# A change to a kernel

A Trainium2 kernel in raw Bass for eight cores. Each change is traced through the code before it is run; then its result is given, and at the end why.

## The inputs

From the reference program:

~~~python
D_MODEL = 2048
BATCH = 4
SEQ = 2048
DEPTH = 2
DEC_BATCH = 32
DEC_SEQ = 1
PAST_LEN = 16384
MIX_WIDTH = D_MODEL
ATTN_WIDTH = MIX_WIDTH // 2
GM_WIDTH = MIX_WIDTH - ATTN_WIDTH
HEAD_DIM = 64
N_HEADS = ATTN_WIDTH // HEAD_DIM
N_KV_HEADS = N_HEADS // 4
GQA_GROUP = N_HEADS // N_KV_HEADS
WINDOW = 128
ROPE_THETA = 10000.0
CHUNK = 128
GM_HEADS = 8
GM_HD = GM_WIDTH // GM_HEADS
D_FF = 11 * D_MODEL // 4
CONV_W = 3
KV_WIDTH = N_KV_HEADS * HEAD_DIM
IN_COLS = ATTN_WIDTH + 2 * KV_WIDTH + 2 * GM_WIDTH
EPS = 1e-6
NEG = -1e30
def setup_inputs(seed: int = 0) -> dict:
    key = jax.random.key(seed)
    ks = jax.random.split(key, 24)
    nrm = lambda k, shape, s: jax.random.normal(k, shape, dtype=jnp.float32) * s
    D = D_MODEL
    return {
        "x_prompt": nrm(ks[0], (BATCH, SEQ, D), 1.0),
        "x_sample": nrm(ks[1], (DEC_BATCH, DEC_SEQ, D), 1.0),
        "cache_k": nrm(ks[2], (DEPTH, DEC_BATCH, WINDOW, N_KV_HEADS, HEAD_DIM), 1.0),
        "cache_v": nrm(ks[3], (DEPTH, DEC_BATCH, WINDOW, N_KV_HEADS, HEAD_DIM), 1.0),
        "state_conv": nrm(ks[4], (DEPTH, DEC_BATCH, CONV_W - 1, D_FF), 1.0),
        "c_prompt": nrm(ks[5], (BATCH, D), 1.0),
        "c_sample": nrm(ks[6], (DEC_BATCH, D), 1.0),
        "w_ada": nrm(ks[7], (DEPTH, D, 6 * D), 0.3 * D ** -0.5),
        "b_ada": nrm(ks[8], (DEPTH, 6 * D), 0.02),
        "g_norm1": 1.0 + nrm(ks[9], (DEPTH, D), 0.02),
        "g_norm2": 1.0 + nrm(ks[10], (DEPTH, D), 0.02),
        "w_in": nrm(ks[11], (DEPTH, D, IN_COLS), D ** -0.5),
        "gm_gain": 1.0 + nrm(ks[12], (DEPTH, GM_WIDTH), 0.02),
        "gm_ws": nrm(ks[13], (DEPTH, GM_HEADS, CHUNK, CHUNK), CHUNK ** -0.5),
        "gm_bs": 1.0 + nrm(ks[14], (DEPTH, GM_HEADS, CHUNK), 0.02),
        "sinks": nrm(ks[15], (DEPTH, N_HEADS), 1.0),
        "w_out": nrm(ks[16], (DEPTH, MIX_WIDTH, D), MIX_WIDTH ** -0.5),
        "w_gate": nrm(ks[17], (DEPTH, D, D_FF), D ** -0.5),
        "w_up": nrm(ks[18], (DEPTH, D, D_FF), D ** -0.5),
        "conv_w": nrm(ks[19], (DEPTH, CONV_W, D_FF), CONV_W ** -0.5),
        "conv_b": nrm(ks[20], (DEPTH, D_FF), 0.02),
        "w_down": nrm(ks[21], (DEPTH, D_FF, D), D_FF ** -0.5),
        "g_final": 1.0 + nrm(ks[22], (D,), 0.02),
    }
~~~

## The kernel

This version passes the check below. Parts that the changes do not touch are left out, as marked.

~~~python
import contextlib
import numpy as np
import concourse.bass as bass
import concourse.mybir as mybir
from concourse.bass_utils import run_bass_kernel_spmd
F32 = mybir.dt.float32
BF16 = mybir.dt.bfloat16
AF = mybir.ActivationFunctionType
ALU = mybir.AluOpType
AX = mybir.AxisListType
D = 2048
NCH = 16
DFF = 5632
NFF = 44
SG = 4
C0 = 124
X0 = 252
PC = 1408
HW = PC - C0 + SG
XW = PC - X0 + SG
# ... lines 21 to 27 left out
ROW = XW * 4
LAYER = [dict(kb=1, qb=2, o0=252, n0=252, f0=254, cut=[252, 640, 1026, 1412], fcut=[254, 640, 1026, 1412]),
         dict(kb=2, qb=3, o0=382, n0=382, f0=384, cut=[382, 727, 1070, 1412], fcut=[384, 727, 1070, 1412])]
def pairs(cut):
    return list(zip(cut[:-1], cut[1:]))
TABLE = [("cT", 80), ("b", 192), ("g", 80), ("cw", 264), ("cb", 88), ("sk", 32), ("skr", 4), ("w00", 16), ("flag", 1),
         ("cos", 13 * 32), ("sin", 13 * 32), ("nsin", 13 * 32)]
TAB = {}
_o = 0
for _n, _w in TABLE:
    TAB[_n] = (_o, _w)
    _o += _w
TABW = _o
TABLE_B = [("ident", 128), ("ones", 128), ("mean", 128), ("mask", 512), ("smask", 136), ("tri", 128), ("bs", 256)]
TABB = {}
_o = 0
for _n, _w in TABLE_B:
    TABB[_n] = (_o, _w)
# ... lines 46 to 52 stand in the diff
        nq, ng = 12 - LAYER[l]["qb"], 12 - LAYER[l]["kb"]
        out += [("kv", l, 0)]
        for t in range(2 * nq + 4):
            if t in (0, nq):
# ... lines 57 to 63 stand in the diff
            if l == 0 and t in ADA_STEPS:
                out += [("ada", 0, 16 + ADA_STEPS.index(t))]
        out += [("u", l, 1), ("u", l, 2)]
        out += [("ada", 0, j) for j in (32, 33)] if l == 0 else []
        out += [("u", l, 3)]
        out += [("ada", 0, j) for j in (34, 35)] if l == 0 else []
        for j in range(4):
            out += [("oa", l, j)]
            out += [("ada", 0, 36 + j)] if l == 0 else []
        out += [("og", l, j) for j in range(4)]
        for fc in range(NFF):
            out += [("gu", l, fc)]
            if 4 <= fc < NFF - 4 and fc % 2 == 0:
                out += [("dn", l, fc // 4 - 1, (fc % 4) // 2)]
            out += [("ada", l, j) for j in ada_late(fc)]
            if l == 0:
                out += [("ada", 1, j) for j in ada_beside(fc)]
# ... lines 81 to 90 left out
SLABS = slab_list()
SLAB = {k: s for s, k in enumerate(SLABS)}
class Counts:
# ... lines 94 to 96 left out
    def sem(self, name):
        if name not in self.handle:
            self.handle[name] = self.es.enter_context(self.nc.semaphore(name))
            self.n[name] = 0
        return self.handle[name]
    def up(self, name, key=None, by=1):
        sem = self.sem(name)
        self.n[name] += by
        self.now[name, key] = self.n[name]
        return sem, by
    def at(self, name, key=None):
        sem = self.sem(name)
        return sem, (self.noted[name, key] if self.noted is not None else 1)
def slab_homes(noted):
    home, before, when = [], [], {}
    inside = [None] * (NS + 2 * FAR)
    for s, key in enumerate(SLABS):
        l, homes = int(s >= SLAB["kv", 1, 0]), range(NS)
# ... lines 115 to 120 left out
        if SLAB["gu", l, 0] <= s < SLAB["dn", l, 9, 0]:
            homes = range(NS + FAR)
        elif SLAB["kv", l, 0] <= s < SLAB["u", l, 0]:
            homes = list(range(NS)) + [NS + FAR, NS + FAR + 1]
        if noted is None:
            q = s % NS
        else:
            q = min(homes, key=lambda i: -1 if inside[i] is None else noted["order", when.get(inside[i], inside[i])])
        home.append(q)
        before.append(inside[q])
        inside[q] = s
    return home, before
def emit(nc, es, noted):
    def din(name, shape):
        return nc.dram_tensor(name, list(shape), F32, kind="ExternalInput").ap()
    def dout(name, shape):
        return nc.dram_tensor(name, list(shape), F32, kind="ExternalOutput").ap()
    w_all = din("w_all", [len(SLABS), 128, 4096])
    x0_d = din("x0", [128, NCH, X0 - C0])
    x_d = din("x", [128, NCH, XW])
# ... lines 141 to 158 left out
    x_keep = nc.dram_tensor("x_keep", [128, NCH, XW], F32, kind="Internal").ap()
    T = Counts(nc, es, noted)
    up, at = T.up, T.at
    pe, act, dve, pool, sp = nc.tensor, nc.scalar, nc.vector, nc.gpsimd, nc.sync
    def sb(name, shape, dt=F32):
        return es.enter_context(nc.sbuf_tensor(name, list(shape), dt))
    x_at = -(-nc.sbuf_base // 32) * 32
    xT = sb("xT", [128, NCH, XW])
    hT = sb("hT", [128, NCH, HW], BF16)
    ring = [sb("ring%d" % i, [128, 4096], BF16) for i in range(NS)]
# ... lines 169 to 178 left out
    def place(name, off, shape, dt=F32):
        return nc.alloc_sbuf_tensor_at(name, list(shape), dt, offset=stage0 + off)
    ring += [place("far%d" % i, 22432 + 8192 * i, [128, 4096], BF16) for i in range(FAR)]
    def place_away(name, off, shape, dt=F32):
        size = int(np.prod(shape[1:])) * (4 if dt == F32 else 2)
        assert off + size <= NCH * ROW, off + size
        return nc.alloc_sbuf_tensor_at(name, list(shape), dt, offset=x_at + off)
    ring += [place_away("away%d" % i, 8192 * i, [128, 4096], BF16) for i in range(FAR)]
    def tab(name, a=0, b=None):
        o, w = TAB[name]
        return table[:, o + a:o + (w if b is None else b)]
    def tabb(name, a=0, b=None):
        o, w = TABB[name]
        return tableb[:, o + a:o + (w if b is None else b)]
# ... lines 193 to 198 left out
    at_bank = {}
    def nxt():
        b = turn[0]
        turn[0] = (b + 1) % around[0]
        return b
    home, before = slab_homes(noted)
    nth = [1 + home[:s].count(home[s]) for s in range(len(SLABS))]
    finished = [0]
    def done(s, name, key):
        T.now["order", s] = finished[0]
        T.now["done", s] = (name, key)
        finished[0] += 1
    def pool_slab(s):
        if before[s] in [("far", 0), ("far", 1)]:
            nm = (before[s][1], 1)
# ... lines 214 to 220 stand in the diff
                pool.wait_ge(*at(part))
        elif before[s] is not None:
            pool.wait_ge(*(at(*noted["done", before[s]]) if noted is not None else at("ada_mm", 0)))
        pool.dma_start(out=ring[home[s]][:, :], in_=w_all[s]).then_inc(T.sem("slab%d_in" % home[s]), 16)
    def all_kept(engine):
        for part in ("x_kept0", "x_kept1", "x_kept2"):
            engine.wait_ge(*at(part))
        engine.wait_ge(*at("x_kept3", 3))
    def pe_slab(s):
        pe.wait_ge(T.sem("slab%d_in" % home[s]), 16 * nth[s])
    def slab(s, k):
        return ring[home[s]][:, :].rearrange("p (k n) -> p k n", k=k)
    hc = lambda g: g - C0
    xc = lambda g: g - X0
    def pe_ada(l, j):
        s = SLAB["ada", l, j]
        b = nxt()
        at_bank["ada", l, j] = b
        pe_slab(s)
        pe.wait_ge(*at(*busy[b]))
        v = slab(s, 16)
# ... lines 242 to 248 left out
    def dve_ada(l, j):
        b = at_bank["ada", l, j]
# ... lines 251 to 254 left out
                          op=ALU.add).then_inc(*up("ada_add", (l, j)))
    def dve_gain(l, pi):
        off = 16 if pi == 0 else 64
        for j in range(0, 16) if pi == 0 else range(24, 40):
            dve.wait_ge(*at("ada_add", (l, j)))
        dve.scalar_tensor_tensor(out=A5[:, 2 * l + pi, :, :], in0=modT[:, l, off:off + 16, :], scalar=1.0,
                                 in1=tab("g", (2 * pi + l) * 16, (2 * pi + l) * 16 + 16).unsqueeze(2).to_broadcast(
                                     [128, 16, 5]), op0=ALU.add, op1=ALU.mult).then_inc(*up("gain5", (l, pi)))
    NO = REGION - 24960
    sq = [place("sq%d" % i, NO + 3136 * i, [128, 4, 392], BF16) for i in range(2)]
    tn = [place("tn%d" % i, NO + 6272 + 6208 * i, [128, 4, 388]) for i in range(2)]
    rs = [place("rs%d" % i, NO + 18688 + 1568 * i, [128, 392]) for i in range(4)]
    x0 = place("x0", 0, [128, NCH, 128])
    TILES = {(0, 0): [(C0, X0)] + pairs(LAYER[0]["cut"]), (0, 1): pairs(LAYER[0]["cut"]), (1, 0): pairs(LAYER[0]["cut"]),
             (1, 1): pairs(LAYER[1]["cut"]), (2, 0): pairs(LAYER[1]["fcut"])}
# ... lines 270 to 276 stand in the diff
    def x_cols(nm, n, c4):
        a, b = TILES[nm][n]
        if a < X0:
            return x0[:, 4 * c4:4 * c4 + 4, :]
        return xT[:, 4 * c4:4 * c4 + 4, xc(a):xc(b)]
    def norm_act_square(nm, n, c4, ready):
        a, b = TILES[nm][n]
        for name, key in ready:
            act.wait_ge(*at(name, key))
        old = prior(nm, n, 2 - c4)
        if old:
            act.wait_ge(*at("nrm_mm", old))
        act.activation(out=sq[c4 % 2][:, :, 0:b - a], in_=x_cols(nm, n, c4), func=AF.Square).then_inc(
            *up("nrm_sq", (nm, n, c4)))
    def norm_pe_mean(nm, n, c4):
        a, b = TILES[nm][n]
        if c4 == 0:
            at_bank["nrm", nm, n] = 7
            pe.wait_ge(*at(*busy[7]))
        pe.wait_ge(*at("nrm_sq", (nm, n, c4)))
        for j in range(4):
            ins = pe.matmul(bank[7][:, 0:b - a], mean, sq[c4 % 2][:, j, 0:b - a], start=(c4 == 0 and j == 0),
                            stop=(c4 == 3 and j == 3))
        ins.then_inc(*up("nrm_mm", (nm, n, c4)))
        busy[7] = ("nrm_sqrt", (nm, n))
    def norm_act_root(nm, n):
        a, b = TILES[nm][n]
        act.wait_ge(*at("nrm_mm", (nm, n, 3)))
        act.activation(out=rs[n][:, 0:b - a], in_=bank[at_bank["nrm", nm, n]][:, 0:b - a], func=AF.Sqrt,
                       bias=eps[:, 0:1]).then_inc(*up("nrm_sqrt", (nm, n)))
    def norm_dve_root(nm, n):
        a, b = TILES[nm][n]
        dve.wait_ge(*at("nrm_sqrt", (nm, n)))
        dve.reciprocal(out=rs[n][:, 0:b - a], in_=rs[n][:, 0:b - a]).then_inc(*up("nrm_rs", (nm, n)))
    def norm_dve_step(nm, n, c4, h_free):
        l, pi = nm
        a, b = TILES[nm][n]
        w, last = b - a, b == PC + SG
        sh = 0 if pi == 0 else 48
        p = w - SG if last else w
        if c4 == 0:
            dve.wait_ge(*at("nrm_rs", (nm, n)))
            dve.wait_ge(*at(*h_free))
# ... lines 320 to 326 stand in the diff
                          op=ALU.mult).then_inc(*up("nrm_t", (nm, n, c4)))
        if last:
            dve.wait_ge(*at("nrm_t", (nm, n, c4)))
            ch = 4 * c4 + 3
            dve.tensor_scalar(out=hT[:, ch, hc(a):hc(a) + p], in0=t[:, 3, 0:p], scalar1=A5[:, 2 * l + pi, ch, 0:1],
                              scalar2=modT[:, l, sh + ch, 0:1], op0=ALU.mult, op1=ALU.add)
            dve.tensor_tensor(out=t[:, :, p:w], in0=t[:, :, p:w], in1=A5[:, 2 * l + pi, 4 * c4:4 * c4 + 4, 1:5],
                              op=ALU.mult).then_inc(*up("nrm_ts", (nm, c4)))
            dve.wait_ge(*at("nrm_ts", (nm, c4)))
            dve.tensor_tensor(out=hT[:, 4 * c4:4 * c4 + 4, hc(PC):hc(PC) + SG], in0=t[:, :, p:w],
                              in1=modT[:, l, sh + 4 * c4:sh + 4 * c4 + 4, 1:5], op=ALU.add).then_inc(
                *up("h_dve", (nm, n, c4)))
    def norm_dve_flag(nm):
        dve.wait_ge(*at("h_act", (nm, 0, 3)))
        dve.tensor_scalar(out=hT[:, :, hc(382):hc(384)], in0=hT[:, :, hc(382):hc(384)], scalar1=tab("flag"),
                          scalar2=None, op0=ALU.mult).then_inc(*up("h_flag", nm))
    def norm_act_step(nm, n, c4, h_free):
        l, pi = nm
        a, b = TILES[nm][n]
        last = b == PC + SG
# ... lines 347 to 353 stand in the diff
            ch = 4 * c4 + j
            ins = act.activation(out=hT[:, ch, hc(a):hc(a) + p], in_=tn[c4 % 2][:, j, 0:p], func=AF.Identity,
                                 bias=modT[:, l, sh + ch, 0:1], scale=A5[:, 2 * l + pi, ch, 0:1])
        ins.then_inc(*up("h_act", (nm, n, c4)))
    def beside_pe(nm, k):
        if k:
            norm_pe_mean(nm, (k - 1) // 4, (k - 1) % 4)
    def beside_act(nm, k, ready, step):
        n, j = divmod(k, 4)
        if k < 12:
            norm_act_square(nm, n, j, ready)
        if n and j == 0:
            norm_act_root(nm, n - 1)
        if n == 3:
            for c4 in range(4):
# ... lines 369 to 372 left out
    def beside_dve(nm, k, step):
        n, j = divmod(k, 4)
        if n == 3:
            norm_dve_root(nm, 2)
            for c4 in range(4):
                step(2, c4)
        elif n and j:
            if j == 1:
                norm_dve_root(nm, n - 1)
            for c4 in ((0,), (1, 2), (3,))[j - 1]:
                step(n - 1, c4)
        elif n == 2 and nm[1] == 1:
            norm_dve_flag(nm)
    def pe_h(nm, n):
        pe.wait_ge(*at("h_act", (nm, n, 3)))
        if nm == (0, 0) or n == len(TILES[nm]) - 1:
            pe.wait_ge(*at("h_dve", (nm, n, 3)))
        if nm[1] == 1 and n == 0:
            pe.wait_ge(*at("h_flag", nm))
    def tile_of(nm, g):
# ... lines 393 to 407 stand in the diff
            if n == 0:
                act.wait_ge(*at("x_in%d" % c4))
            if i >= 2:
                act.wait_ge(*at("nrm_mm", (nm, turns[i - 2][1], turns[i - 2][0])))
            act.activation(out=sq[i % 2][:, :, 0:b - a], in_=x_cols(nm, n, c4), func=AF.Square).then_inc(
                *up("nrm_sq", (nm, n, c4)))
        def pe_mean(i):
            c4, n = turns[i]
            a, b = TILES[nm][n]
            q = 4 + n
            pe.wait_ge(*at("nrm_sq", (nm, n, c4)))
            for j in range(4):
                ins = pe.matmul(bank[q][:, 0:b - a], mean, sq[i % 2][:, j, 0:b - a], start=(c4 == 0 and j == 0),
                                stop=(c4 == 3 and j == 3))
            ins.then_inc(*up("nrm_mm", (nm, n, c4)))
            at_bank["nrm", nm, n] = q
            busy[q] = ("nrm_sqrt", (nm, n))
        def dve_pair(k):
            ch, last = 2 * k, k == 7
            dve.wait_ge(*at("ada_add", (0, k)))
            dve.scalar_tensor_tensor(out=A5[:, 0, ch:ch + 2, :], in0=modT[:, 0, 16 + ch:18 + ch, :], scalar=1.0,
                                     in1=tab("g", ch, ch + 2).unsqueeze(2).to_broadcast([128, 2, 5]), op0=ALU.add,
                                     op1=ALU.mult).then_inc(*up("gain2", k))
            for n in range(nt):
                a, b = TILES[nm][n]
                w, end = b - a, b == PC + SG
                p = w - SG if end else w
                i = nt * k + n
# ... lines 436 to 439 left out
                src = x0[:, ch:ch + 2, :] if a < X0 else xT[:, ch:ch + 2, xc(a):xc(b)]
                if k == 0:
                    dve.wait_ge(*at("nrm_rs", (nm, n)))
                dve.tensor_tensor(out=t[:, 0:2, 0:w], in0=src, in1=rs[n][:, 0:w].unsqueeze(1).to_broadcast([128, 2, w]),
                                  op=ALU.mult).then_inc(*up("nrm_t", (nm, n, k)))
                dve.wait_ge(*at("nrm_t", (nm, n, k)))
                if n == 0:
                    dve.wait_ge(*at("gain2", k))
                ins = dve.tensor_scalar(out=hT[:, ch + 1, hc(a):hc(a) + p], in0=t[:, 1, 0:p], scalar1=A5[:, 0, ch + 1, 0:1],
                                        scalar2=modT[:, 0, ch + 1, 0:1], op0=ALU.mult, op1=ALU.add)
                if end:
# ... lines 451 to 453 left out
                    ins = dve.tensor_tensor(out=hT[:, ch:ch + 2, hc(PC):hc(PC) + SG], in0=t[:, 0:2, p:w],
                                            in1=modT[:, 0, ch:ch + 2, 1:5], op=ALU.add)
                ins.then_inc(*up("h_dve", mark(i)))
        def act_pair(k):
            ch = 2 * k
            act.wait_ge(*at("gain2", k))
            for n in range(nt):
                a, b = TILES[nm][n]
                p = b - a - SG if b == PC + SG else b - a
                i = nt * k + n
                act.wait_ge(*at("nrm_t", (nm, n, k)))
                act.activation(out=hT[:, ch, hc(a):hc(a) + p], in_=tn[i % 2][:, 0, 0:p], func=AF.Identity,
                               bias=modT[:, 0, ch, 0:1], scale=A5[:, 0, ch, 0:1]).then_inc(*up("h_act", mark(i)))
        def mark(i):
            k, n = divmod(i, nt)
            return (nm, n, 3) if k == 7 else (nm, n, ("pair", k))
        def pe_side():
# ... lines 471 to 473 left out
            for k, j in enumerate(FIRST):
                pe_ada(0, j)
                if k < 4:
                    for n in range(nt):
                        pe_mean(nt * k + n)
            around[0] = 8
        def act_side():
# ... lines 481 to 484 left out
            for i in range(4 * nt):
                act_square(i)
            for n in range(nt):
                norm_act_root(nm, n)
            for k in range(8):
                act_pair(k)
        def dve_side():
# ... lines 492 to 497 left out
            for j in FIRST[:FREE]:
                dve_ada(0, j)
            for n in range(nt):
                norm_dve_root(nm, n)
            for k in range(8):
                for j in FIRST[max(2 * k, FREE):2 * k + 2]:
                    dve_ada(0, j)
                dve_pair(k)
        def pool_side():
            pool.dma_start(out=tableb[:, :], in_=tableb_d).then_inc(*up("tableb_in", None, 16))
            for j in FIRST:
                pool_slab(SLAB["ada", 0, j])
# ... lines 510 to 512 left out
    def mixing_memory(l):
        kb0 = LAYER[l]["kb"]
        groups = list(range(kb0, 11)) + ["s"]
        NG = len(groups)
        WX = PC + SG - LAYER[l]["o0"]
# ... lines 518 to 524 left out
        M.update(KT=mem("KT1", [128, 2, (11 - kb0) * 128], BF16), ksm=mem("ksm1", [128, 2, 8], BF16),
                 V=mem("V1", [128, 11 - kb0, 128], BF16), Vsm=mem("Vsm1", [128, 128], BF16),
                 P=[mem("Pr%d" % i, [128, 4, 256], BF16) for i in range(2)],
                 PT=[mem("PT%d" % i, [128, 8, 128], BF16) for i in range(2)])
        M["rows0"] = off[0] // ROW
        M.update(ggf=mem("ggf", [128, 1024]), ggs=mem("ggs", [SG, 1024]), gain=mem("gain_t", [128, 1024]))
        M["rows1"] = off[0] // ROW
        M.update(wm=mem("wm", [128, 8, 128], BF16), junk=mem("junk", [128, 512], BF16), ssq=mem("ssq", [128, NG, 2]),
                 rstd=mem("rstd", [128, NG, 2]), wsd=mem("wsd", [SG, 8, SG], BF16),
                 Gall=mem("Gall", [128, 8, NG, 128], BF16))
# ... lines 535 to 544 left out
    def pe_gate_unit(l, h, ti):
        s = SLAB["u", l, h // 2]
        a, z = pairs(LAYER[l]["cut"])[ti]
        if h % 2 == 0 and ti == 0:
            pe_slab(s)
        v = slab(s, 16)
# ... lines 551 to 559 left out
    def act_gate_unit(l, h, ti, A):
        a, z = pairs(LAYER[l]["cut"])[ti]
# ... lines 562 to 565 left out
    def attention(l):
        nm = (l, 0)
# ... lines 568 to 571 left out
        kvs = list(range(kb0, 11)) + ["small"]
        qs = list(range(qb0, 11)) + ["small"]
        nq = len(qs)
        WX = PC + SG - o0
# ... lines 576 to 593 left out
        hsq = mem("hsq", [128, NCH, 8], BF16)
        Qz = mem("Qz", [64, 2, 160], BF16)
        Qe = mem("Qe", [64, 2, 32], BF16)
        Ps = mem("Ps", [64, 136], BF16)
        PTs = mem("PTs", [128, 64], BF16)
        PTx = mem("PTx", [8, 64], BF16)
        st = [mem("st%d" % i, [128, 7, 4]) for i in range(3)]
        qb = [mem("qb%d" % i, [128, 512], BF16) for i in range(2)]
        qT = mem("qT", [128, 4, 128], BF16)
        spare = mem("spare", [128, 2])
        kf, ks_, vf, vs_ = [mem("st_" + c, [128, 128]) for c in ("kf", "ks", "vf", "vs")]
        assert offs[0] <= ACTA, offs[0]
        actA = place("actA_%d" % l, ACTA, [128, 8, WX], BF16)
        ac = lambda g: g - o0
        steps = 2 * nq + 4
# ... lines 609 to 615 stand in the diff
            return (p, n - 1) if n else (p - 1, nq - 2) if p else None
        def rope_index(kind, b):
            if b != "small":
                return b - 1
            return 10 + l + (1 if kind == "q" else 0)
        def rows(b):
            return 8 if b == "small" else 128
        def kb_last(n):
            return max(k for k in range(len(kvs)) if k % KB == n % KB)
        def pe_kv(p, n):
            s = SLAB["kv", l, p]
            b = kvs[n]
            R = rows(b)
            q = nxt()
            at_bank["kv", p, n] = q
            if p == 0 and b != "small":
                pe_h(nm, tile_of(nm, 128 * b + 128))
            pe.wait_ge(*at(*busy[q]))
            v = slab(s, 16)
            if p == 0 and b == "small":
                pe.wait_ge(*at("h_small", l))
            cols = (lambda c: hsk[:, c, :]) if b == "small" else (lambda c: hT[:, c, hc(128 * b):hc(128 * b + 128)])
            for c in range(NCH):
                ins = pe.matmul(bank[q][0:R, 0:256], cols(c), v[:, c, :], start=(c == 0), stop=(c == NCH - 1))
            ins.then_inc(*up("kv_mm", (l, p, n)))
            done(s, "kv_mm", (l, p, n))
            busy[q] = ("v_copy", (l, p, n))
        def pe_ktr(p, n):
            b = kvs[n]
            R = rows(b)
            q = nxt()
            at_bank["ktr", p, n] = q
            pe.wait_ge(*at("k_rope", (l, p, n)))
            pe.wait_ge(*at(*busy[q]))
            for i in range(2):
                for par in range(2):
                    ins = pe.transpose(out=bankb[q][64 * par:64 * par + 64, i * 128:i * 128 + R],
                                       in_=kb[n % KB][0:R, i * 64:(i + 1) * 64], identity=ident[0:R, 0:R])
            ins.then_inc(*up("k_tr", (l, p, n)))
            busy[q] = ("k_T", (l, p, n))
        def pe_q(p, n):
# ... lines 657 to 662 left out
            for half in range(2):
                s = SLAB["q", l, p, half]
                if n == 0:
                    pe_slab(s)
                v = slab(s, 8)
# ... lines 668 to 694 left out
        def pe_scores(p, n):
            pe.wait_ge(*at("q_Ts" if qs[n] == "small" else "q_T", (l, p, n)))
            if qs[n] == "small":
                q = nxt()
                at_bank["s", p, n, 0] = q
                pe.wait_ge(*at("k_T", (l, p, len(kvs) - 1)))
                pe.wait_ge(*at("v_copy", (l, p, len(kvs) - 1)))
# ... lines 702 to 783 left out
        def pe_gv(ps, n):
# ... lines 785 to 789 left out
            g0 = hc(PC) if b == "s" else hc(128 * b)
            for half in range(2):
                s = SLAB["gv", l, ps, half]
                if n == 0:
                    pe_slab(s)
                v = slab(s, 8)
# ... lines 796 to 799 left out
                    done(s, "gv_mm", (l, ps, n))
            ins.then_inc(*up("gv_mm", (l, ps, n)))
            busy[q] = ("gv_gelu", (l, ps, n))
        def pe_side():
            around[0], turn[0] = 6, 0
            pe_slab(SLAB["kv", l, 0])
            early = 2 if l else 0
            if early:
                for t in range(6):
                    pe_kv(0, t)
                for t in range(early):
                    pe_q(0, t)
                for t in range(len(kvs)):
                    pe_ktr(0, t)
# ... lines 814 to 822 stand in the diff
                if inside(t - 2):
                    pe_qtr(*pn(t - 2))
                if early <= t and inside(t):
                    pe_q(*pn(t))
                if gv_at(t):
# ... lines 828 to 839 stand in the diff
                    pe_ptr(*pn(t - 3))
                if ada_at(t):
                    pe_ada(0, ada_at(t))
                if inside(t - 2):
                    pe_scores(*pn(t - 2))
            around[0] = 8
        def act_table(func):
            k = 0 if func == AF.Exp else 1
            act.activation(out=spare[:, k:k + 1], in_=eps[:, 0:1], func=func)
        def act_exp(p, n):
            if qs[n] == "small":
                q = at_bank["s", p, n, 0]
                s = st[2]
                act.wait_ge(*at("nm", (l, p, n, 1)))
                if p:
# ... lines 855 to 898 left out
        def act_o(p, n):
# ... lines 900 to 903 left out
            if b == "small":
# ... lines 905 to 907 left out
                act.activation(out=actA[:, 4 * p:4 * p + 4, ac(PC):ac(PC) + SG], in_=src[:, :, 4:8],
# ... lines 909 to 912 left out
        def act_kv(p, n):
            b = kvs[n]
            R = rows(b)
            q = at_bank["kv", p, n]
            act.wait_ge(*at("k_rope", (l, p, n)))
            dst = Vsm[p][0:8, :] if b == "small" else V[p][:, b - kb0, :]
            if l and p and n == 0:
                all_kept(act)
            if b in (10, "small"):
                f = vf if b == 10 else vs_
                if p:
                    act.wait_ge(*at("kv_out", (l, 0)))
                act.activation(out=f[0:R, :], in_=bank[q][0:R, 128:256], func=AF.Copy).then_inc(*up("v_f32", (l, p, n)))
            act.activation(out=dst, in_=bank[q][0:R, 128:256], func=AF.Copy).then_inc(*up("v_copy", (l, p, n)))
        def act_kT(p, n):
            b = kvs[n]
            R = rows(b)
            q = at_bank["ktr", p, n]
            act.wait_ge(*at("k_tr", (l, p, n)))
            dst = ksm[p][:, :, :] if b == "small" else KT[p][:, :, (b - kb0) * 128:(b - kb0 + 1) * 128]
            act.activation(out=dst, in_=bankb[q][:, 0:256].rearrange("p (i n) -> p i n", i=2)[:, :, 0:R],
                           func=AF.Copy).then_inc(*up("k_T", (l, p, n)))
        def act_gelu(ps, n):
            R = SG if M["groups"][n] == "s" else 128
            act.wait_ge(*at("gv_mm", (l, ps, n)))
            if l and n == ps == 0:
                all_kept(act)
            src = bank[at_bank["gv", ps, n]][0:R, :]
            if M["groups"][n] not in (10, "s"):
                src = src.rearrange("p (h c) -> p h c", h=4)
            act.activation(out=M["gelu"](ps, n), in_=src, func=AF.Gelu_apprx_tanh).then_inc(*up("gv_gelu", (l, ps, n)))
# ... lines 944 to 955 stand in the diff
                    act_qT(*pn(t - 2))
                if inside(t - 3):
                    act_exp(*pn(t - 3))
                    if gv_at(t) or u_at(t):
                        act_table(AF.Gelu_apprx_tanh)
                if gv_at(t):
# ... lines 962 to 971 stand in the diff
                    act_pT(*pn(t - 3))
        last_rope = []
        def dve_rope(key, src, dst, nh, R, ri):
            if last_rope:
                dve.wait_ge(*at(*last_rope[-1]))
            x = src.rearrange("p (h a f) -> p h a f", h=nh, a=2)
            cb = tab("cos", ri * 32, ri * 32 + 32)[0:R, :].unsqueeze(1).to_broadcast([R, 2 * nh, 32])
            sn = tab("sin", ri * 32, ri * 32 + 32)[0:R, :].unsqueeze(1).to_broadcast([R, nh, 32])
            ns = tab("nsin", ri * 32, ri * 32 + 32)[0:R, :].unsqueeze(1).to_broadcast([R, nh, 32])
            a = ta[0:R, 0:64 * nh]
            b = tb[0:R, 0:64 * nh].rearrange("p (h a f) -> p h a f", h=nh, a=2)
            dve.tensor_tensor(out=a.rearrange("p (g f) -> p g f", f=32), in0=src.rearrange("p (g f) -> p g f", f=32),
                              in1=cb, op=ALU.mult)
            dve.tensor_tensor(out=b[:, :, 0, :], in0=x[:, :, 1, :], in1=ns, op=ALU.mult)
            dve.tensor_tensor(out=b[:, :, 1, :], in0=x[:, :, 0, :], in1=sn, op=ALU.mult).then_inc(*up("rope_t", key))
            dve.wait_ge(*at("rope_t", key))
            return dve.tensor_tensor(out=dst, in0=a, in1=tb[0:R, 0:64 * nh], op=ALU.add)
        def dve_small_h():
            dve.wait_ge(*at("h_act", (nm, len(TILES[nm]) - 1, 3)))
            dve.wait_ge(*at("h_dve", (nm, len(TILES[nm]) - 1, 3)))
            for dst, g in ((hsk, 128 * kb0 - 4), (hsq, qh)):
                dve.tensor_copy(out=dst[:, :, 0:4], in_=hT[:, :, hc(g):hc(g) + 4])
                ins = dve.tensor_copy(out=dst[:, :, 4:8], in_=hT[:, :, hc(PC):hc(PC) + SG])
            ins.then_inc(*up("h_small", l))
        def dve_k(p, n):
            b = kvs[n]
            R = rows(b)
            q = at_bank["kv", p, n]
            dve.wait_ge(*at("kv_mm", (l, p, n)))
            if n >= KB:
                dve.wait_ge(*at("k_tr", (l, p, n - KB)))
            elif p:
                dve.wait_ge(*at("k_tr", (l, p - 1, kb_last(n))))
            dst = kb[n % KB][0:R, :]
            if b in (10, "small"):
                f = kf if b == 10 else ks_
                if p:
                    dve.wait_ge(*at("kv_out", (l, p - 1)))
                dve_rope((l, "k", p, n), bank[q][0:R, 0:128], f[0:R, :], 2, R, rope_index("k", b)).then_inc(
                    *up("k_f32", (l, p, n)))
                dve.wait_ge(*at("k_f32", (l, p, n)))
                dve.tensor_copy(out=dst, in_=f[0:R, :]).then_inc(*up("k_rope", (l, p, n)))
            else:
                dve_rope((l, "k", p, n), bank[q][0:R, 0:128], dst, 2, R, rope_index("k", b)).then_inc(
                    *up("k_rope", (l, p, n)))
            last_rope.append(("k_rope", (l, p, n)))
# ... lines 1018 to 1104 left out
            b = M["groups"][n]
            R = SG if b == "s" else 128
            g = M["gelu"](ps, n)
            flat = b in (10, "s")
            dve.wait_ge(*at("gv_gelu", (l, ps, n)))
            if n == ps == 0:
                dve.memset(M["ssq"][:, :, :], 0.0).then_inc(*up("gv_zero", l))
                dve.wait_ge(*at("gv_zero", l))
            else:
                dve.wait_ge(*at("gv_ssq", (l, ps, n - 1) if n else (l, ps - 1, NG - 1)))
            o = M["junk"][0:R, :] if flat else M["junk"][0:R, :].rearrange("p (h c) -> p h c", h=4)
            dve.scalar_tensor_tensor(out=o, in0=g, scalar=1.0, in1=g, op0=ALU.mult, op1=ALU.mult,
                                     accum_out=M["ssq"][0:R, n, ps:ps + 1]).then_inc(*up("gv_ssq", (l, ps, n)))
        def dve_side():
# ... lines 1119 to 1129 stand in the diff
                        dve_pnorm(*pn(t - 3), 0)
                if gv_at(t - 1):
                    dve_gv(*gv_at(t - 1))
                if inside(t - 3):
# ... lines 1134 to 1141 stand in the diff
                    dve_pT(*pn(t - 3))
                if ada_at(t):
                    dve_ada(0, ada_at(t))
            if gv_at(steps - 1):
                dve_gv(*gv_at(steps - 1))
        def pool_caches(p):
            if p:
                pool.wait_ge(*at("pv_mm", (l, p - 1, nq - 1)))
            elif l:
                pool.wait_ge(*at("down_mm", (0, 10, 15, 2)))
                pool.wait_ge(*at("keep_out", 0))
            pool.dma_start(out=cK[:, :, :].rearrange("p k n -> p (k n)"), in_=ckT_d[l, p]).then_inc(
                *up("cache_in", (l, p, 0), 16))
            pool.dma_start(out=cV[:, :, :].rearrange("p k n -> p (k n)"), in_=cv_d[l, p]).then_inc(
                *up("cache_in", (l, p), 16))
        def pool_side():
            for key in SLABS[SLAB["kv", l, 0]:SLAB["u", l, 0]]:
                pool_slab(SLAB[key])
                if key in [("gv", l, 0, 1), ("gv", l, 1, 1)]:
                    pool_caches(key[2])
        def sp_side():
# ... lines 1163 to 1166 left out
            for p in range(2):
                n10, nsm = len(kvs) - 2, len(kvs) - 1
# ... lines 1169 to 1179 left out
    def dve_into_x(l, gate, m, b, a, z, wait, mark):
        w = z - a
        p = w - SG if z == PC + SG else w
        dve.wait_ge(*at(*wait))
        ins = dve.scalar_tensor_tensor(out=xT[:, m, xc(a):xc(a) + p], in0=bank[b][:, 0:p],
                                       scalar=modT[:, l, gate + m, 0:1], in1=xT[:, m, xc(a):xc(a) + p], op0=ALU.mult,
                                       op1=ALU.add)
        if z == PC + SG:
            ins = dve.tensor_copy(out=sacc[:, m, :], in_=bank[b][:, p:w])
        ins.then_inc(*up(*mark))
    def dve_samples(l, gate, wait, key, m0=0, m1=NCH):
# ... lines 1191 to 1194 left out
        dve.tensor_tensor(out=xT[:, m0:m1, xc(PC):xc(PC) + SG], in0=xT[:, m0:m1, xc(PC):xc(PC) + SG],
                          in1=sacc[:, m0:m1, :], op=ALU.add).then_inc(*up("x_s2", key))
    def pe_out(l, kind, act_of, order, tiles, extra):
        seen = []
        o0 = LAYER[l]["o0"]
        for n, (j, ti) in enumerate(order):
            s = SLAB[kind, l, j]
# ... lines 1202 to 1205 left out
            v = slab(s, 8)
# ... lines 1207 to 1218 left out
    def gated_mlp(l, nm2, actA, nq, M):
# ... lines 1220 to 1223 left out
        WX = PC + SG - o0
        ac = lambda g: g - o0
        tiles = pairs(L["cut"])
# ... lines 1227 to 1231 left out
        banks_s = [list(range(qb0, qb0 + 4)), list(range(qb0 + 4, qb0 + 8)), list(range(qb0 + 8, 11))]
# ... lines 1233 to 1289 left out
        def act_side():
# ... lines 1291 to 1303 left out
            for k in range(13):
                ready = [("x_s2", (l, "og", k - 8))] if k >= 8 else [("out_add", (l, "og", 4 * (k % 4) + 3, k // 4))]
                beside_act(nm2, k, ready, lambda n, c4: norm_act_step(nm2, n, c4, ("u_mm", (l, 7, 2))))
        def dve_gate(h):
            for x, blocks in enumerate(banks_s):
# ... lines 1309 to 1314 left out
                if x == 2:
                    dve.tensor_tensor(out=A[h][:, 0:nh], in0=bank[q][:, 256:256 + nh], in1=A[h][:, 0:nh], op=ALU.mult)
                    ins = dve.tensor_tensor(out=A[h][:, ac(PC):ac(PC) + SG], in0=bank[q][:, 264:264 + SG],
                                            in1=A[h][:, ac(PC):ac(PC) + SG], op=ALU.mult)
                ins.then_inc(*up("sg_gate", (l, h, x)))
        def dve_side():
# ... lines 1321 to 1326 left out
            for n in [NG - 1, NG - 2] + list(range(NG - 2)):
# ... lines 1328 to 1366 left out
            for k in range(13):
# ... lines 1368 to 1373 left out
                beside_dve(nm2, k, lambda n, c4: norm_dve_step(nm2, n, c4, ("u_mm", (l, 7, 2))))
        def pool_side():
            for key in SLABS[SLAB["u", l, 0]:SLAB["gu", l, 0]]:
                pool_slab(SLAB[key])
        def sp_side():
            def come_back(k):
                m, end = back[k], back[k + 1]
                src = x_keep[:, m:end, xc(o0):XW] if l else x_d[:, m:end, :]
                sp.dma_start(out=xT[:, m:end, xc(o0):XW] if l else xT[:, m:end, :], in_=src).then_inc(
# ... lines 1383 to 1398 left out
    def channel_mlp(l, nm2, nm_next):
# ... lines 1400 to 1403 left out
        WF = PC + SG - f0
# ... lines 1405 to 1424 left out
        def pe_down(g, m, ti):
            s = SLAB["dn", l, g, m // 8]
# ... lines 1427 to 1432 left out
            v = slab(s, 4)
# ... lines 1434 to 1440 left out
        def pe_last(m, ti):
# ... lines 1442 to 1445 left out
            for g in (9, 10):
                s = SLAB["dn", l, g, m // 8]
# ... lines 1448 to 1451 left out
                v = slab(s, 4)
# ... lines 1453 to 1459 left out
        def pe_gate(fc, ti):
            a, z = tiles[ti]
            v = slab(SLAB["gu", l, fc], 32)
# ... lines 1463 to 1472 left out
        def pe_up(fc, ti):
            a, z = tiles[ti]
            v = slab(SLAB["gu", l, fc], 32)
# ... lines 1476 to 1483 left out
            done(SLAB["gu", l, fc], "up_mm", (l, fc, ti))
        def pe_side():
            for part in turns:
                fc = part[0][0]
                dn = downs(fc)
                if part[0][1] == 0:
                    pe_slab(SLAB["gu", l, fc])
# ... lines 1491 to 1512 left out
        def act_tap0(fc, ti):
# ... lines 1514 to 1519 left out
            old = c_before(fc, ti)
            if old:
                act.wait_ge(*at("glu", old))
# ... lines 1523 to 1530 left out
        def act_side():
# ... lines 1532 to 1537 left out
            for k in range(13):
                ready = [("x_s2", (l, "dn", 10, k - 8))] if k >= 8 else [("down_add", (l, 10, 4 * (k % 4) + 3, k // 4))]
                beside_act(nm_next, k, ready, final_act if nm_next[0] == 2 else
                           lambda n, c4: norm_act_step(nm_next, n, c4, ("up_mm", (l, NFF - 1, 2))))
# ... lines 1542 to 1567 left out
        def dve_side():
# ... lines 1569 to 1605 left out
            for k in range(13):
# ... lines 1607 to 1611 left out
                beside_dve(nm_next, k, final_dve if nm_next[0] == 2 else
                           lambda n, c4: norm_dve_step(nm_next, n, c4, ("up_mm", (l, NFF - 1, 2))))
        AT_ONCE = (2, 3)
        def final_dve(n, c4):
# ... lines 1616 to 1618 left out
            if n == 2 and c4 in AT_ONCE:
                for ch in range(4 * c4, 4 * c4 + 4):
                    v = xT[:, ch, xc(a):xc(z)]
# ... lines 1622 to 1625 left out
            v = xT[:, 4 * c4:4 * c4 + 4, xc(a):xc(z)]
            dve.tensor_tensor(out=v, in0=v, in1=rs[n][:, 0:z - a].unsqueeze(1).to_broadcast([128, 4, z - a]),
                              op=ALU.mult).then_inc(*up("fin_t", (n, c4)))
        def final_act(n, c4):
# ... lines 1630 to 1633 left out
            for j in range(4):
                ch = 4 * c4 + j
                v = xT[:, ch, xc(a):xc(z)]
                ins = act.activation(out=v, in_=v, func=AF.Copy, scale=tab("g", 64 + ch, 65 + ch))
            ins.then_inc(*up("fin_y", (n, c4)))
        def pool_side():
            for key in SLABS[SLAB["gu", l, 0]:SLAB["dn", l, 10, 1] + 1]:
                pool_slab(SLAB[key])
        def sp_side():
# ... lines 1643 to 1653 left out
            if l == 1:
                for n, (a, z) in enumerate(tiles):
                    for c4 in range(4):
                        sp.wait_ge(*(at("fin_z", c4) if n == 2 and c4 in AT_ONCE else at("fin_y", (n, c4))))
                        sp.dma_start(out=y_o[:, 4 * c4:4 * c4 + 4, a - f0:z - f0],
                                     in_=xT[:, 4 * c4:4 * c4 + 4, xc(a):xc(z)]).then_inc(*up("y_out", (n, c4), 16))
# ... lines 1660 to 1663 left out
            else:
                for ti, (a, z) in enumerate(tiles[:2]):
                    a = max(a, LAYER[1]["o0"])
                    sp.wait_ge(*at("down_add", (l, 10, 15, ti)))
                    sp.dma_start(out=x_keep[:, :, xc(a):xc(z)], in_=xT[:, :, xc(a):xc(z)]).then_inc(
                        *up("x_kept%d" % ti, None, 16))
                a, z = tiles[2]
                for c4 in range(4):
                    sp.wait_ge(*at("x_s2", (l, "dn", 10, c4)))
                    sp.dma_start(out=x_keep[:, 4 * c4:4 * c4 + 4, xc(a):xc(z)],
                                 in_=xT[:, 4 * c4:4 * c4 + 4, xc(a):xc(z)]).then_inc(
# ... lines 1675 to 1681 left out
    return T.now
# ... lines 1683 to 1696 left out
def _cols(a):
    return np.ascontiguousarray(a.reshape(-1, 128).T)
def _slab(key, w):
    kind, l = key[0], key[1]
    if kind == "ada":
# ... lines 1702 to 1722 left out
def kernel(**inputs):
# ... lines 1724 to 1816 left out
    res = run_bass_kernel_spmd(_NC_CACHE["nc"], in_maps, core_ids=list(range(8)))
# ... lines 1818 to 1845 left out
~~~

## The check

Each version is built for the chip and then run in the instruction-level simulator with its race detector on. The run must end, and the outputs must be finite and agree with the reference within bounds. A version can fail by a data race, a semaphore race, a deadlock, NaN or inf, wrong values, a read of memory that it has not written, or a refusal by the build. The simulator fills memory that was never written with NaN and refuses most reads of bytes that still belong to an earlier tile. The race detector takes semaphore waits and drains, with what follows from them, as order. Queue order serves between TensorE's matmuls and transposes, except in the row-tile case below; on another engine it does not order a compute instruction's write after an earlier compute instruction's read, whatever the distance. It also counts as data races, when nothing orders them, two engines on one PSUM bank and 32-partition quadrant, reads included; two matmuls from different row tiles of one tiling mode into one bank and quadrant; and two Pool instructions in which different Q7 cores both read or both write the same 16 partitions, the cores being counted from each operand's start partition. A wait on an engine's compute instruction covers its earlier compute instructions. Most reads of SBUF or PSUM bytes last written under another tensor's name are refused, padding included.

## Change 1, to the kernel above

~~~diff
--- before.py
+++ after.py
@@ -46,7 +46,7 @@
     _o += _w
 TABBW = _o
 FIRST = [j + k for j in range(8) for k in (8, 0)]
-ADA_STEPS = list(range(2, 9)) + list(range(15, 24))
+ADA_STEPS = list(range(4, 11)) + list(range(15, 24))
 def slab_list():
     out = [("ada", 0, j) for j in FIRST]
     for l in range(2):
@@ -57,7 +57,7 @@
                 out += [("q", l, t // nq, half) for half in range(2)]
             if t in (2, 2 + ng):
                 out += [("gv", l, (t - 2) // ng, half) for half in range(2)]
-            if t == 1:
+            if t == (1 if l else 4):
                 out += [("kv", l, 1)]
             if t == 2 * nq + 1:
                 out += [("u", l, 0)]
@@ -214,7 +214,7 @@
             pool.wait_ge(*at("h_act", (nm, 2, 3)))
             pool.wait_ge(*at("h_dve", (nm, 2, 3)))
         elif before[s] == ("away", 0):
-            pool.wait_ge(*at("nrm_t", ((0, 0), 3, 7)))
+            pool.wait_ge(*at("nrm_t", ((0, 0), 2, 7)))
         elif before[s] == ("away", 1):
             pool.wait_ge(*at("nrm_t", ((1, 0), 2, 0)))
             for part in ("x_kept0", "x_kept1", "x_kept2"):
@@ -270,7 +270,7 @@
     norm_seq = [(0, 0), (0, 1), (1, 0), (1, 1), (2, 0)]
     def prior(nm, n, k):
         i = norm_seq.index(nm)
-        steps = [(norm_seq[0], t, 3) for t in range(len(TILES[norm_seq[0]]))]
+        steps = [(norm_seq[0], t, 3) for t in range(3)] + [(norm_seq[0], 3, c) for c in range(4)]
         steps += [(m, t, c) for m in norm_seq[1:i + 1] for t in range(len(TILES[m])) for c in range(4)]
         j = steps.index((nm, n, 0)) - k
         return steps[j] if j >= 0 else None
@@ -320,7 +320,7 @@
         old = prior(nm, n, 2 - c4)
         if old:
             dve.wait_ge(*at("h_act", old))
-            if TILES[old[0]][old[1]][1] == PC + SG:
+            if old[0] == (0, 0) or TILES[old[0]][old[1]][1] == PC + SG:
                 dve.wait_ge(*at("h_dve", old))
         t = tn[c4 % 2]
         dve.tensor_tensor(out=t[:, :, 0:w], in0=x_cols(nm, n, c4), in1=rs[n][:, 0:w].unsqueeze(1).to_broadcast([128, 4, w]),
@@ -347,7 +347,7 @@
         p = b - a - SG if last else b - a
         sh = 0 if pi == 0 else 48
         if c4 == 0:
-            act.wait_ge(*at("gain5", (l, pi)))
+            act.wait_ge(*(at("gain2", 7) if nm == (0, 0) else at("gain5", (l, pi))))
             act.wait_ge(*at(*h_free))
         act.wait_ge(*at("nrm_t", (nm, n, c4)))
         for j in range(3 if last else 4):
@@ -393,15 +393,21 @@
         return [n for n, (a, b) in enumerate(TILES[nm]) if a < g <= b][0]
     def prologue():
         nm = (0, 0)
-        nt = len(TILES[nm])
+        nt = len(TILES[nm]) - 1
         FREE = 6
+        cut = xc(TILES[nm][nt][0])
         turns = [(c4, n) for c4 in range(4) for n in range(nt)]
         def sp_side():
             sp.dma_start(out=table[:, :], in_=table_d).then_inc(*up("table_in", None, 16))
             sp.dma_start(out=x0[:, :, :], in_=x0_d).then_inc(*up("x0_in", None, 16))
             for c4 in range(4):
-                sp.dma_start(out=xT[:, 4 * c4:4 * c4 + 4, :], in_=x_d[:, 4 * c4:4 * c4 + 4, :]).then_inc(
+                sp.dma_start(out=xT[:, 4 * c4:4 * c4 + 4, 0:cut], in_=x_d[:, 4 * c4:4 * c4 + 4, 0:cut]).then_inc(
                     *up("x_in%d" % c4, None, 16))
+            s = SLAB["ada", 0, FIRST[-1]]
+            sp.wait_ge(T.sem("slab%d_in" % home[s]), 16 * nth[s])
+            for c4 in range(4):
+                sp.dma_start(out=xT[:, 4 * c4:4 * c4 + 4, cut:XW], in_=x_d[:, 4 * c4:4 * c4 + 4, cut:XW]).then_inc(
+                    *up("x_end_in%d" % c4, None, 16))
         def act_square(i):
             c4, n = turns[i]
             a, b = TILES[nm][n]
@@ -609,7 +615,9 @@
         pn = lambda g: divmod(g, nq)
         inside = lambda g: 0 <= g < 2 * nq
         gv_at = lambda t: divmod(t - 2, NG) if 0 <= t - 2 < 2 * NG else None
-        kv_at = lambda t: t - 1 if 0 <= t - 1 < len(kvs) else None
+        ahead = len(kvs) if l else 7
+        later = [(0, n) for n in range(ahead, len(kvs))] + [(1, n) for n in range(len(kvs))]
+        kv_at = lambda t: later[t - 2 + l] if 0 <= t - 2 + l < len(later) else None
         u_at = lambda t: [divmod(2 * (t - 2 * nq - 1) + k, 3) for k in range(2)] if t > 2 * nq else []
         ada_at = lambda t: 16 + ADA_STEPS.index(t) if l == 0 and t in ADA_STEPS else None
         def before(p, n):
@@ -814,9 +822,11 @@
                     if t in (1, 3, 5, 6):
                         pe_kv(0, {1: 6, 3: 7, 5: 8, 6: 9}[t])
             else:
-                for t in range(len(kvs) + 1):
-                    if t < len(kvs):
+                for t in range(ahead + 1):
+                    if t < ahead:
                         pe_kv(0, t)
+                    if 1 <= t < 5:
+                        norm_pe_mean(nm, 3, t - 1)
                     if t >= 1:
                         pe_ktr(0, t - 1)
             for t in range(steps):
@@ -828,12 +838,12 @@
                     pe_gv(*gv_at(t))
                 if inside(t - 4):
                     pe_values(*pn(t - 4))
-                if kv_at(t) is not None:
-                    if t == 1:
+                if kv_at(t):
+                    if kv_at(t) == (1, 0):
                         pe_slab(SLAB["kv", l, 1])
-                    pe_kv(1, kv_at(t))
-                if kv_at(t - 1) is not None:
-                    pe_ktr(1, kv_at(t - 1))
+                    pe_kv(*kv_at(t))
+                if kv_at(t - 1):
+                    pe_ktr(*kv_at(t - 1))
                 for unit in u_at(t):
                     pe_gate_unit(l, *unit)
                 if inside(t - 3):
@@ -944,12 +954,19 @@
         def act_side():
             if l:
                 act.wait_ge(*at("keep_out", 0))
-            for t in range(len(kvs) + 1):
-                if t < len(kvs):
+            for t in range(ahead + 1):
+                if t < ahead:
                     act_kv(0, t)
+                if l == 0 and 1 <= t < 5:
+                    norm_act_square(nm, 3, t - 1, [("x_end_in%d" % (t - 1), None)])
+                if l == 0 and t == 5:
+                    norm_act_root(nm, 3)
                 if t >= 1:
                     act_kT(0, t - 1)
             for t in range(steps):
+                if l == 0 and t < 2:
+                    for c4 in ((0, 1), (2, 3))[t]:
+                        norm_act_step(nm, 3, c4, ("gain2", 7))
                 if inside(t - 3):
                     act_table(AF.Exp)
                 if inside(t - 2):
@@ -962,10 +979,10 @@
                     act_gelu(*gv_at(t))
                 if inside(t - 4):
                     act_o(*pn(t - 4))
-                if kv_at(t) is not None:
-                    act_kv(1, kv_at(t))
-                if kv_at(t - 1) is not None:
-                    act_kT(1, kv_at(t - 1))
+                if kv_at(t):
+                    act_kv(*kv_at(t))
+                if kv_at(t - 1):
+                    act_kT(*kv_at(t - 1))
                 for unit in u_at(t):
                     act_gate_unit(l, *unit, M["A"])
                 if inside(t - 3):
@@ -1119,11 +1136,18 @@
             if l:
                 dve.wait_ge(*at("keep_out", 0))
             dve.memset(Qz[:, :, :], 0.0).then_inc(*up("Qz_zero", l))
-            for t in range(len(kvs)):
-                if t == len(kvs) - (4 if l else 1):
+            for t in range(ahead):
+                if l and t == len(kvs) - 4:
                     dve_small_h()
                 dve_k(0, t)
+                if l == 0 and t == 4:
+                    norm_dve_root(nm, 3)
             for t in range(steps):
+                if l == 0 and t < 2:
+                    for c4 in ((0, 1), (2, 3))[t]:
+                        norm_dve_step(nm, 3, c4, ("gain2", 7))
+                if l == 0 and t == 2:
+                    dve_small_h()
                 if inside(t - 3):
                     dve_max(*pn(t - 3))
                     if qs[pn(t - 3)[1]] != "small":
@@ -1134,8 +1158,8 @@
                     dve_pnorm(*pn(t - 3), 1)
                 if inside(t - 1):
                     dve_q(*pn(t - 1))
-                if kv_at(t) is not None:
-                    dve_k(1, kv_at(t))
+                if kv_at(t):
+                    dve_k(*kv_at(t))
                 if inside(t - 2) and pn(t - 2)[1] == nq - 1:
                     dve_small_q(pn(t - 2)[0])
                 if inside(t - 3):
~~~

### Trace

1. The diff in order.
   - `ADA_STEPS` starts at 4; slab `("kv", 0, 1)` moves to t == 4.
   - The Pool wait for `("away", 0)` goes from `nrm_t` (3,7) to (2,7).
   - `prior` gains four steps for tile 3.
   - `norm_dve_step` waits `h_dve` for old (0,0) keys; `norm_act_step` waits `gain2` 7.
   - The prologue has nt = 3, and the x load is split at `cut` with new semaphores `x_end_in0..3`.
   - `ahead`, `later` and a new `kv_at` appear.
   - The PE, ACT and DVE sides do tile 3 of the norm inside attention: bank 7, `sq`, `tn`, `rs[3]`.

2. Slab order. For l = 0, nq = 10, ng = 11 and steps = 24. The list at t = 0 gives kv 0 and the q slabs, at t = 2 two gv slabs, at t = 4 kv 1, then ada 16. On PE, `later` is (0,7)..(0,10) then (1,0)..(1,10), so `kv_at(2)` = (0,7), `kv_at(6)` = (1,0) and `kv_at(16)` = (1,10). `pe_slab(kv 1)` falls at t = 6. The order on PE of ada 16 and 17 (t = 4, 5) against kv 1 differs from the list, but each home has its own count. Both ada slabs are read before kv 1, so PE can free rings early. `kv_at(t)` returns a nonempty tuple, so its truth test is sound. For l = 1, `later[t-1]` starts at (1,0), as before.

3. Does the split x load cover all columns? TILES[(0,0)] is (124,252), (252,640), (640,1026), (1026,1412), so cut = 1026 - 252 = 774. The first DMAs write columns 0:774, the later ones 774:1160. Tiles 1 and 2 end at column 774 exactly. Tile 3 waits `x_end_in(c4)` before each square, which covers the write.

4. Are `sq` and `tn` reused safely? For tile 3, `prior` has index 3. c4 = 0 gives (tile 1, 3), c4 = 1 gives (tile 2, 3), c4 = 2 gives (3, 0). Prologue squares i = 10 (tile 1) used `sq[0]` and i = 11 used `sq[1]`: match. The last pairs are i = 22 (tile 1) on `tn[0]` and i = 23 on `tn[1]`: match. `mark` gives k = 7 the key (nm, n, 3) for both `h_act` and `h_dve`, and the DVE step now waits both. Closed.

5. Bank 7 and PE readiness. `around[0]` is 6 in attention, so `nxt()` gives banks 0 to 5, and the mean takes bank 7 behind its wait on `busy[7]`. Means run at t = 1..4 and the square at t - 1 is issued on ACT at the same t. The root is on ACT at t = 5, behind `act_kv(0, 5)`, and on DVE after `dve_k(0, 4)`. DVE waits `nrm_sqrt` before going on to `dve_k(0, 5)`. ACT at t = 5 first does `act_kv(0, 5)`, which waits `k_rope` (0,5), which comes from `dve_k(0, 5)`.

6. Is that a cycle? ACT order at t = 5 is `act_kv(0,5)`, then `norm_act_root(nm,3)`. DVE order after t = 4 is `norm_dve_root(nm,3)`, then `dve_k(0,5)`.
   - `act_kv` opens with `act.wait_ge(*at("k_rope", (l, p, n)))` with n = 5.
   - `norm_dve_root` opens with `dve.wait_ge(*at("nrm_sqrt", (nm, n)))` with n = 3, placed before the rope of n = 5.
   - The increment of `nrm_sqrt` (3) sits behind the ACT wait.

   The printed loops settle the order. ACT: `for t in range(ahead + 1): if t < ahead: act_kv(0, t)` stands first in the body, and `if l == 0 and t == 5: norm_act_root(nm, 3)` stands after it. DVE: `dve_k(0, t)`, then `if l == 0 and t == 4: norm_dve_root(nm, 3)`. So DVE blocks on `nrm_sqrt` 3 before issuing `k_rope` 5, while ACT blocks on `k_rope` 5 before issuing the root.

7. Can either wait be met otherwise? `at` returns the noted value after the increment of that very key. `nrm_sqrt` counts 1, 2, 3 for tiles 0 to 2 and 4 for tile 3, so the DVE wait is ≥ 4 and only the blocked activation supplies it. `k_rope` for (0,5) is the sixth increment, and `dve_k` alone increments it. Both engines issue their streams in order; no other engine increments either name. The cycle stands on every schedule in which both reach that point.

8. The Pool wait. `away0` and `away1` lie at `x_at + 0` and `+ 8192`, with ROW = 1160 × 4 = 4640 bytes. They cover bytes 0 to 16384, that is chunks 0 to 3, columns past 774 included (chunk 0 bytes 3096 to 4640). The wait is now `nrm_t` ((0,0), 2, 7), which DVE reaches at the end of the prologue. Tile 3's x arrives by the `x_end_in` DMAs and is read by the ACT square and by `norm_dve_step` at t = 0 and 1 of the main loop. Does anything order an away slab after those? Pool's own slabs before it wait for ada products when they replace FIRST slabs; the choice of home rests on left-out lines 115 to 120. If an away home is taken among the early kv, q and gv slabs, the slab DMA overwrites xT chunks 0 to 3 with nothing ordering it against the SP DMA or the later reads. That is a data race over the same bytes.

9. Which comes first? The away DMA can start once `nrm_t` (2,7) is reached, in the prologue's tail. The `x_end_in` DMAs wait only for the last FIRST slab. Both run before kv block 5. The race would thus be met while the first kv blocks run, before the stall of step 6. It depends on home selection in unseen lines, while the cycle is wholly in printed lines.

10. Other reuse of xT. For l = 0 the gelu output at t = 2 goes into xT's rows, and ACT has by then waited `nrm_t` (3,3) at t = 1, so DVE has read all of tile 3. `dve_small_h` at t = 2 waits `h_act` and `h_dve` (3,3), both issued at t < 2. The small kv block (0,10) comes at t = 5. Closed.

11. Weighing. Two faults stand: the ACT and DVE cycle between `k_rope` (0,0,5) and `nrm_sqrt` (0,0) tile 3, certain on every schedule and fully printed, and a likely race of an away slab with tile 3's x, resting on unseen home selection. The pass in which the semaphore values are noted is only emitted and never run, so it shows no stall; the run of the real pass does. The certain fault ranks first: the forecast is a hang, with the data race as the main alternative.

Verdict before the run: it deadlocks (chance of passing: 3 in 100).

### Result

The version failed with a data race.

~~~text
RaceCondition: Single-core race (core 0)
WRITE(away0_45) without proper synchronization with prior op WRITE(xT) that updates x_end_in0 to 16, but this WRITE only waited on x_end_in0 >= 0. Both are SDMA packets (numbered per (queue, engine) ring, over the whole run, in the order their producers registered them): prior is packets on HWDGE queue of SP (qSPDynamicHW) engines 0,1,2,3,4,5,6,7,8,9,10,11,12,13,14,15 (#6 on engine 0); current is packets on SWDGE queue 0 (qPoolDynamic) engines 0,1,2,3,4,5,6,7,8,9,10,11,12,13,14,15 (#24 on engine 0): different DMA queues, and nothing but a waited semaphore orders packets across queues. Remedy:  [cut]
Prior Instruction I-63 :  SP DMACopy out=[dt.float32@xT_set+774:[[18560, 128], [1160, 4], [1, 386]]] in=[dt.float32@x_set+774:[[18560, 128], [1160, 4], [1, 386]]] queue=qSPDynamicHW mode=Copy oob_is_err=True cce_op=AluOpType.bypass single_packet=False ant_dge_precooked=True  update:S[x_end_in0]+=16
Current Instruction I-5917 :  PL DMACopy out=[dt.bfloat16@away0_45_set:[[4096, 128], [1, 4096]]] in=[dt.float32@w_all_set+11010048:[[4096, 128], [1, 4096]]] queue=qPoolDynamic mode=Copy oob_is_err=True cce_op=AluOpType.bypass single_packet=False ant_dge_precooked=False  update:S[slab7_in]+=16
~~~

## Trying a fix

Step 8 found this race: `away0_45` (`slab7_in`) overwrites `xT` unordered with `x_end_in0`. The `("away", 0)` wait can name `nrm_t` ((0, 0), 3, 0), whose chain covers chunks 0 to 3. Step 6's cycle remains, so DVE's root moves behind `dve_k(0, 5)`.

~~~diff
--- before.py
+++ after.py
@@ -215,5 +215,5 @@
             pool.wait_ge(*at("h_dve", (nm, 2, 3)))
         elif before[s] == ("away", 0):
-            pool.wait_ge(*at("nrm_t", ((0, 0), 2, 7)))
+            pool.wait_ge(*at("nrm_t", ((0, 0), 3, 0)))
         elif before[s] == ("away", 1):
             pool.wait_ge(*at("nrm_t", ((1, 0), 2, 0)))
@@ -1141,5 +1141,5 @@
                     dve_small_h()
                 dve_k(0, t)
-                if l == 0 and t == 4:
+                if l == 0 and t == 5:
                     norm_dve_root(nm, 3)
             for t in range(steps):
~~~

`nrm_t` ((0, 0), 3, 0) follows the root, all four squares of tile 3 and hence the x loads, and the away slabs touch only chunks 0 to 3. DVE reaches it without needing the kv 1 slab. With `k_rope` 5 issued before the root, ACT can pass `act_kv(0, 5)`. The risk is left-out placement: attention tensors or cache loads may share bytes with `sq`, `tn` or `rs[3]`. A pass is more likely than not. Chance of passing: 66 in 100.

The patched version passed the check.

The run confirms that the two hunks together pass; the patched version was not run on a chip. The Pool wait cures the race. It holds the slab only until tile 3's first `nrm_t`, so the split load and the later kv blocks stay. No run tested the move of the root alone, so that hunk is not proven, though the printed loops show the cycle that it removes. The forecast's worry over left-out placement was a guess, and the run shows no fault there.

## Why change 1 failed

The rule is in the message and in the Trainium skill's DMA page: only a completion semaphore, waited for directly or through a chain, orders a Pool DMA behind an SP DMA. In the earlier kernel the guard was `nrm_t` (3, 7), which followed the `x_in` waits, made at the tile 0 squares, and tile 3's reads of `xT`. After the change, `nrm_t` (2, 7) implies nothing about the late columns.

A chip could be harmed (not run): if the slab lands first, the late x overwrites it, and if the slab lands after x but before tile 3's reads, x is lost.

The trace in hindsight. Step 8 reached the real race, and step 11 ranked it wrongly. Step 9 had already said the race would be met "before the stall of step 6"; step 11 then called it only "likely", resting on "unseen home selection".

The printed code was stronger than that. Homes for `SLAB["kv", l, 0] <= s < SLAB["u", l, 0]` include `NS + FAR` and `NS + FAR + 1`, and the branch `before[s] == ("away", 0)` serves a slab that takes one of them, with a new wait that cannot cover tile 3. DVE raises that count in the prologue, so Pool needs no kv block 5 to pass it. Which slab takes the home does rest partly on left-out lines, but the message settles it for this run: the offset 11010048 in `w_all` is 21 × 128 × 4096, and slab 21 of the new list is `("kv", 0, 1)`.

Step 1 miscounts a detail that does not bear on the failure: `prior` now lists four steps for tile 3 where it listed one, so it gains three.

The cycle of steps 5 and 6 is sound by the printed loops, though no run shows it: the race stopped the failing version first. The patched version does not have it, because `norm_dve_root` stands at t == 5, behind `dve_k(0, 5)`.

To carry over. When a load is split and its later part delayed, recheck every guard that lets another DMA reuse the same bytes: the awaited step must follow the late part's arrival and last read on those bytes. With a race and a deadlock found, ask first whether the race's accesses stand behind the stall.
